# A change to a kernel

A Trainium2 kernel in raw Bass. Each change is traced through the code before it is run; then its result is given, and at the end why.

## The inputs

From the reference program:

~~~python
D_MODEL = 2048
BATCH = 1
SEQ = 512
DEPTH = 1
DEC_BATCH = 8
DEC_SEQ = 1
PAST_LEN = 1024
PAGE_SIZE = 128
MIX_WIDTH = D_MODEL
C_CONV = MIX_WIDTH // 2
N_HEADS = 8
HEAD_DIM = (MIX_WIDTH - C_CONV) // N_HEADS
ATTN_W = N_HEADS * HEAD_DIM
CONV_W = 31
N_IDX_HEADS = 16
D_IDX = 64
TOPK_MAX = 256
D_FF = 4 * D_MODEL
ROPE_THETA = 10000.0
EPS = 1e-6
Q_BLOCK = 128
IN_SPLITS = (C_CONV, 2 * C_CONV, 2 * C_CONV + ATTN_W, 2 * C_CONV + 2 * ATTN_W,
             2 * C_CONV + 3 * ATTN_W, 2 * C_CONV + 3 * ATTN_W + N_IDX_HEADS * D_IDX,
             2 * C_CONV + 3 * ATTN_W + N_IDX_HEADS * D_IDX + D_IDX)
D_IN = 2 * C_CONV + 3 * ATTN_W + N_IDX_HEADS * D_IDX + D_IDX + N_IDX_HEADS
kernel_name = 'hymba_conformer_dsa_step'
F32 = jnp.float32
_drawn_inputs = setup_inputs
def setup_inputs(seed: int = 0) -> dict:
    key = jax.random.key(seed)
    ks = iter(jax.random.split(key, 32))
    def nrm(shape, scale):
        return jax.random.normal(next(ks), shape, F32) * scale
    n_pages = PAST_LEN // PAGE_SIZE
    n_used = DEC_BATCH * n_pages
    n_pool = n_used + n_used // 4
    x_prompt = nrm((BATCH, SEQ, D_MODEL), 1.0)
    x_sample = nrm((DEC_BATCH, DEC_SEQ, D_MODEL), 1.0)
    cache_k = nrm((DEPTH, n_pool, PAGE_SIZE, N_HEADS, HEAD_DIM), 1.0)
    cache_v = nrm((DEPTH, n_pool, PAGE_SIZE, N_HEADS, HEAD_DIM), 1.0)
    cache_kidx = nrm((DEPTH, n_pool, PAGE_SIZE, D_IDX), 1.0)
    state_conv = nrm((DEPTH, DEC_BATCH, CONV_W - 1, C_CONV), 0.5)
    page_table = jax.random.permutation(next(ks), n_pool)[:n_used].reshape(DEC_BATCH, n_pages).astype(jnp.int32)
    c_prompt = nrm((BATCH, D_MODEL), 1.0)
    c_sample = nrm((DEC_BATCH, D_MODEL), 1.0)
    return {
        'x_prompt': x_prompt,
        'x_sample': x_sample,
        'cache_k': cache_k,
        'cache_v': cache_v,
        'cache_kidx': cache_kidx,
        'state_conv': state_conv,
        'page_table': page_table,
        'c_prompt': c_prompt,
        'c_sample': c_sample,
        'norm1_g': 1.0 + nrm((DEPTH, D_MODEL), 0.02),
        'w_ada': nrm((DEPTH, D_MODEL, 6 * D_MODEL), D_MODEL ** -0.5),
        'b_ada': nrm((DEPTH, 6 * D_MODEL), 0.02),
        'w_in': nrm((DEPTH, D_MODEL, D_IN), D_MODEL ** -0.5),
        'conv_w': nrm((DEPTH, CONV_W, C_CONV), CONV_W ** -0.5),
        'conv_b': nrm((DEPTH, C_CONV), 0.02),
        'conv_ln_g': 1.0 + nrm((DEPTH, C_CONV), 0.02),
        'conv_ln_b': nrm((DEPTH, C_CONV), 0.02),
        'w_out': nrm((DEPTH, MIX_WIDTH, D_MODEL), MIX_WIDTH ** -0.5),
        'norm2_g': 1.0 + nrm((DEPTH, D_MODEL), 0.02),
        'w_ff1': nrm((DEPTH, D_MODEL, D_FF), D_MODEL ** -0.5),
        'w_ff2': nrm((DEPTH, D_FF, D_MODEL), D_FF ** -0.5),
        'final_g': 1.0 + nrm((D_MODEL,), 0.02),
    }
def setup_inputs(seed=0):
    import zlib
    import numpy as np
    out = dict(_drawn_inputs(seed))
    spreads = {}
    factors = {'norm1_g': 2.83,
     'conv_b': 5.823,
     'conv_ln_g': 22.468,
     'conv_ln_b': 57.193,
     'norm2_g': 9.889,
     'final_g': 21.907}
    for name, (base, spread) in spreads.items():
        noise = np.random.default_rng([zlib.crc32(name.encode()), seed]).standard_normal(out[name].shape)
        drawn = base * np.exp(spread * noise) if base else spread * noise
        out[name] = __import__('jax').numpy.asarray(drawn.astype(out[name].dtype))
    for name, factor in factors.items():
        out[name] = (out[name] * factor).astype(out[name].dtype)
    return out
~~~

## The kernel

This version passes the check below. Parts that the changes do not touch are left out, as marked.

~~~python
import concourse.bass as bass
from concourse import mybir
F32 = mybir.dt.float32
F32R = mybir.dt.float32r
U32 = mybir.dt.uint32
I32 = mybir.dt.int32
ACT = mybir.ActivationFunctionType
ALU = mybir.AluOpType
AX = mybir.AxisListType.X
ds = bass.ds
P = 128
D = 2048
KT = D // P
NP = 512
NS = 8
N = NP + NS
NH = N // 2
QT = NP // P
C = 1024
CT = C // P
H = 8
HI = 16
DI = 64
W = 31
# ... lines 25 to 40 left out
KU = 4
RAW = 4
SPLIT = 8
T_QI, T_MISC, T_Q, T_K, T_V, T_CONV, T_OUT, T_FF = 0, 8, 9, 17, 25, 33, 49, 65
# ... lines 45 to 53 left out
def build(nc, a, o):
# ... lines 55 to 72 left out
    a_hi = keep("a_hi", [P, KT, N], F32R)
    a_lo = keep("a_lo", [P, KT, N], F32R)
# ... lines 75 to 83 left out
    cw = keep("cw", [P, CT, W + 1])
# ... lines 85 to 104 left out
    xT = sx("xT", [P, KT, N])
    stat = region(sx.here[0])
    rstd = stat("rstd", [P, N])
    sq = stat("sq", [P, 2, N])
    cwrow = at("cwrow", [W, C], F32, stat.here[0])
    t1 = stat("t1", [P, 2, N])
# ... lines 111 to 114 left out
    q = m0("q", [P, H, N])
    k = m0("k", [P, H, N])
    conv = m0("conv", [P, CT, N])
    qi = at("qi", [P, HI // 2, N], F32, X + 2 * 16640)
    sc = m0("sc", [P, 1280])
    wtok = m0("wtok", [P, QT, HI])
    vs = m0("vs", [P, H, NS])
# ... lines 122 to 130 left out
    rope = e0("rope", [P, 4, N])
    sw = e0("sw", [P, 2, N])
    kv = e0("kv", [P, 2, N])
    kiT = e0("kiT", [P, N])
    wiT = e0("wiT", [HI, N])
# ... lines 136 to 153 left out
    kg = l0("kg", [P, 2, C])
    vg = l0("vg", [P, 2, C])
    vh = l0("vh", [P, QT, P])
    pr = l0("pr", [P, 1280])
    qh = l0("qh", [P, N])
    qsb = l0("qsb", [P, H])
    u = l0("u", [P, W - 1 + NP])
    us = l0("us", [P, NS, W])
    ua = l0("ua", [P, N])
    sg = l0("sg", [P, N])
    ust = at("ust", [P, NS, W], F32, l0.here[0])
    acc = l0("acc", [P, 2, NP])
# ... lines 166 to 169 left out
    cwb = l0("cwb", [P, W + 1])
# ... lines 171 to 173 left out
    yb = l0("yb", [P, NS])
    yb2 = l0("yb2", [P, NS])
# ... lines 176 to 179 left out
    b_hi = at("b_hi", [P, FB, N], F32R, X)
    b_lo = at("b_lo", [P, FB, N], F32R, X + 16640)
# ... lines 182 to 186 left out
    ps = nc.alloc_psum_tensor("ps", [P, 8, 512], F32)
    xspill = nc.dram_tensor("xspill", [P, KT * N], F32).ap()
# ... lines 189 to 217 left out
    idx_ready, idx_tr, rows_ready, snew_ready = sem("idx_ready"), sem("idx_tr"), sem("rows_ready"), sem("snew_ready")
    qh_set, s_mm, p_max, p_exp, p_inv, p_ready, p_tr, pT_ready, pv_mm, pv_out = (
        sem("qh_set"), sem("s_mm"), sem("p_max"), sem("p_exp"), sem("p_inv"), sem("p_ready"), sem("p_tr"),
        sem("pT_ready"), sem("pv_mm"), sem("pv_out"))
    vh_in, st_in, kg_in, vg_in, ridx_set = sem("vh_in"), sem("st_in"), sem("kg_in"), sem("vg_in"), sem("ridx_set")
    qsb_set, qb_mm, km_done, sT_tr, s_max, s_exp, s_ready, sp_tr, pTs_ready, pvs_mm, pvs_out = (
        sem("qsb_set"), sem("qb_mm"), sem("km_done"), sem("sT_tr"), sem("s_max"), sem("s_exp"), sem("s_ready"),
        sem("sp_tr"), sem("pTs_ready"), sem("pvs_mm"), sem("pvs_out"))
    u_ready, u_staged, us_stated, u_stored, state_out = (
        sem("u_ready"), sem("u_staged"), sem("us_stated"), sem("u_stored"), sem("state_out"))
    u_zero, conv_done = sem("u_zero"), sem("conv_done")
# ... lines 229 to 244 left out
    def pick(t, i):
        return t[:, ds(i, 1), :].rearrange("p a n -> p (a n)")
    def pick2(t, i):
        return t[:, ds(i, 1), :].rearrange("p a (h n) -> p (a h) n", h=2)
# ... lines 249 to 253 left out
    w_out = a["w_out"].rearrange("l (u k p) n -> p (l u) k n", k=KU, p=P)
# ... lines 255 to 261 left out
    kv_out = [o["k_prompt"].rearrange("l b (t p) h d -> p (l b t) h d", p=P),
# ... lines 263 to 265 left out
    with nc.Block() as block:
        @block.sync
        def _(sp):
            sp.dma_start(crow[0:1, :], a["c_prompt"]).then_inc(c_in, 16)
            sp.dma_start(crow[1:9, :], a["c_sample"]).then_inc(c_in, 16)
            sp.dma_start(ident[:], a["const_ident"]).then_inc(ident_in, 16)
            at_row = 0
            for name, n in (("norm1_g", KT), ("norm2_g", KT), ("conv_b", CT), ("conv_ln_g", CT), ("conv_ln_b", CT)):
                sp.dma_start(vrow[at_row:at_row + n, :], a[name].rearrange("l (f p) -> (l f) p", p=P)).then_inc(vec_in, 16)
                at_row += n
            sp.dma_start(brow[0:96, :], a["b_ada"].rearrange("l (f p) -> (l f) p", p=P)).then_inc(vec_in, 16)
            sp.dma_start(cwrow[:, :], a["conv_w"].rearrange("l w c -> (l w) c")).then_inc(vec_in, 16)
            sp.dma_start(prow[:], a["page_table"].rearrange("(a b) p -> a (b p)", a=1)).then_inc(pt_in, 16)
            sp.dma_start(xrow[:], a["x_sample"].rearrange("b s d -> (b s) d")).then_inc(xs_in, 16)
            xp = a["x_prompt"].rearrange("b (t p) d -> p (b t) d", p=P)
            for t in range(QT):
                if t >= 2:
                    sp.wait_ge(x_tr, 4 * (t - 1))
                sp.dma_start(xtok[:, t % 2, :], xp[:, t, :]).then_inc(x_in[t % 2], 16)
            sp.dma_start(o["conv_sample"][0, :, 0:W - 2, :], a["state_conv"][0, :, 1:W - 1, :]).then_inc(state_out, 16)
            def load_ada(c):
                for g in range(4):
                    if not isinstance(c, int):
                        sp.wait_ge(ada_lo_done, 4 * (c - 1) + g + 1)
                    sp.dma_start(ada[:, g, :].rearrange("p (k n) -> p k n", k=4), w_ada[:, g, :, ds(c * 512, 512)]
                                 ).then_inc(ada_landed[g], 16)
            loop(sp, ADA_FIRST, load_ada)
            def load(G, src, waits=(0, 1, 2, 3)):
                for uu in range(4):
                    if (not isinstance(G, int) or G >= 1) and waits[uu] is not None:
                        sp.wait_ge(lo_done, 4 * (G - 1) + waits[uu] + 1)
                    sp.dma_start(raw[:, uu, :].rearrange("p (k m) -> p k m", k=KU), src(uu)).then_inc(raw_landed[uu], 16)
            def in_tile(T, col):
                load(T, lambda uu: w_in[:, uu, :, ds(col, P)])
            def ada_pair(c, e, n):
                for g in range(2):
                    if isinstance(n, int) and n == 0:
                        pass
                    elif isinstance(n, int) and n > 2 * ADA_OUT:
                        sp.wait_ge(ada_used, 4 * ADA_FIRST + 2 * (n - 1) + g + 1)
                    else:
                        sp.wait_ge(ada_lo_done, 4 * ADA_FIRST + 2 * (n - 1) + g + 1)
                    sp.dma_start(adl[:, g, :].rearrange("p (k n) -> p k n", k=4), w_ada[:, 2 * e + g, :, ds(c * 512, 512)]
                                 ).then_inc(adl_landed[g], 16)
            in_tile(0, 5120)
            in_tile(1, 5120 + P)
            sp.wait_ge(spilled, 16)
            sp.wait_ge(nlo_done, KT + 1)
            for i, name in enumerate(("const_cos", "const_sin", "const_icos", "const_isin")):
                sp.dma_start(rope[:, i, :], a[name]).then_inc(const_in, 16)
            sp.dma_start(caus[:], a["const_future"]).then_inc(const_in, 16)
            sp.dma_start(onehot[:], a["const_onehot"]).then_inc(const_in, 16)
            sp.dma_start(ptab[:], a["page_table"]).then_inc(const_in, 16)
            loop(sp, 6, lambda i: in_tile(T_QI + 2 + i, 5120 + (2 + i) * P), first=0)
            in_tile(T_MISC, MISC_COL)
            loop(sp, 24, lambda i: in_tile(T_Q + i, 2048 + i * P), first=0)
            def conv_tiles(j):
                in_tile(T_CONV + 2 * j, j * P)
# ... lines 324 to 345 stand in the diff
            def out_tiles(i):
                for e in range(2):
                    load(T_OUT + 2 + 2 * i + e, lambda uu: w_out[:, (uu + 2) % 4, :, ds((2 + 2 * i + e) * P, P)],
                         waits=(0, 2, None, 3))
                    ada_pair(ADA_FIRST + i + e, 1 - e, 2 * i + e + 1)
            loop(sp, KT // 2 - 1, out_tiles)
            def up_tile(b, i):
                load(T_FF + b * 16 + i, lambda uu: w_ff1[:, uu, :, ds((b * FB + i) * P, P)])
            def block_tiles(b, i0):
                with sp.Fori(i0, FB) as i:
                    up_tile(b, i)
                with sp.Fori(0, KT // 2) as i:
                    load(T_FF + b * 16 + 8 + i,
                         lambda uu: w_ff2[:, ds(b, 1), uu % 2, :, ds((2 * i + uu // 2) * P, P)].rearrange("p a k n -> p (a k) n"))
            up_tile(0, 0)
            ada_pair(ADA_FIRST + ADA_OUT - 1, 1, 2 * ADA_OUT - 1)
            up_tile(0, 1)
            for n in range(2 * ADA_GAP):
                ada_pair(ADA_FIRST + ADA_OUT + n // 2, n % 2, 2 * ADA_OUT + n)
            with sp.Fori(0, 1) as b:
                block_tiles(b, 2)
            with sp.Fori(1, BLOCKS) as b:
                block_tiles(b, 0)
            sp.wait_ge(state_out, 16)
        @block.gpsimd
        def _(pool):
            def split_lo(G, gp):
                for uu in range(4):
                    pool.wait_ge(hi_done, 4 * G + uu + 1)
                    nc.gpsimd.tensor_tensor(w_lo[:, 4 * gp + uu, :, :].rearrange("p k m -> p (k m)"), raw[:, uu, :],
                                            w_hi[:, 4 * gp + uu, :, :].rearrange("p k m -> p (k m)").bitcast(F32),
                                            ALU.subtract).then_inc(lo_done, 1)
            def split_pair(G, gp):
                split_lo(G, gp)
                split_lo(G + 1, 1 - gp)
            nc.gpsimd.memset(ones[:], 1.0).then_inc(ones_set, 1)
            pool.wait_ge(pt_in, 16)
            with pool.Fori(0, NS // 2) as m:
                for e in range(2):
                    for page in range(PAGES):
                        r = pool.value_load(prow[0:1, ds(m * (2 * PAGES) + e * PAGES + page, 1)], min_val=0,
                                            max_val=a["cache_kidx"].shape[1] - 1)
                        pool.dma_start(kraw[:, ds(m, 1), page, e, :].rearrange("p a d -> p (a d)"),
                                       kidx_pages[ds(r, 1)].rearrange("a s d -> s (a d)")).then_inc(kraw_in, 16)
            loop(pool, 17, lambda i: split_pair(2 * i, 0), first=0)
            split_lo(34, 0)
            def gathers(j):
                pool.wait_ge(rows_ready, 1)
                if not isinstance(j, int) or j > 0:
                    pool.wait_ge(km_done, j)
                    pool.wait_ge(vg_in, 32 * j)
                nc.gpsimd.tensor_copy(ridx[:], rows[:, :, ds(j, 1)].rearrange("p t a -> p (t a)")).then_inc(ridx_set, 1)
                pool.drain()
                for t in range(2):
                    nc.gpsimd.indirect_dma_start(kg[:, t, :], None, cache_k,
                                                 bass.IndirectOffsetOnAxis(ap=ridx[:, t:t + 1], axis=0)).then_inc(kg_in, 16)
                split_lo(T_CONV + 2 + 2 * j + 1, 0)
# ... lines 403 to 405 left out
                else:
                    pool.wait_ge(pvs_mm, j)
# ... lines 408 to 410 left out
            def conv_loop(j):
                split_lo(T_CONV + 2 + 2 * j, 1)
                gathers(j)
            loop(pool, CT, conv_loop)
            loop(pool, (U_ALL // 4 - 51) // 2, lambda i: split_pair(51 + 2 * i, 1), first=0)
        @block.scalar
        def _(act):
            def copy(out, in_):
                return nc.scalar.activation(out, in_, ACT.Copy)
            def split_hi(G, gp, which=range(4)):
                for uu in which:
                    act.wait_ge(raw_landed[uu], 16 * (G + 1))
                    if not isinstance(G, int) or G >= 2:
                        act.wait_ge(split_used, 4 * G + uu - 7)
                    copy(w_hi[:, 4 * gp + uu, :, :].rearrange("p k m -> p (k m)"), raw[:, uu, :]).then_inc(hi_done, 1)
# ... lines 426 to 441 left out
            def hs_split(n):
                act.wait_ge(hs_done, n)
                copy(a_hi[:, :, NP:N], hs[:]).then_inc(hs_hi, 1)
            def norm_hi(n, shift):
                for f in range(KT):
                    act.wait_ge(t1_done, KT * n + f + 1)
                    nc.scalar.activation(a_hi[:, f, 0:NP], t1[:, f % 2, 0:NP], ACT.Identity,
# ... lines 449 to 507 left out
            copy(qis[:].rearrange("p (m e) b -> p m e b", e=2)[:, :, 0, :], qi[0:DI, :, NP:N])
            copy(qis[:].rearrange("p (m e) b -> p m e b", e=2)[:, :, 1, :], qi[DI:P, :, NP:N]).then_inc(qis_set, 1)
# ... lines 510 to 522 left out
            def q_body(i):
                for e in range(2):
# ... lines 525 to 532 left out
                    copy(qisb[e * DI:(e + 1) * DI, e, :], qis[:, :, ds(b, 1)].rearrange("p h a -> p (h a)"))
                    copy(wib[:], wisel[:, ds(b, 1), :].rearrange("p a n -> p (a n)")).then_inc(qisb_set, 1)
# ... lines 535 to 541 left out
            def kv_flush(n, slot, out, out_s, h):
# ... lines 543 to 548 left out
                act.dma_start(out[:, :, ds(h, 1), :].rearrange("p t a d -> p t (a d)"),
                              kvst[:, slot, :].rearrange("p (t d) -> p t d", d=P)).then_inc(kv_stored[slot], 16)
                act.dma_start(out_s[:, ds(h, 1), :].rearrange("p a d -> p (a d)"), kvsts[:, slot, :]).then_inc(kv_stored[slot], 16)
            def k_body(i):
                for e in range(2):
                    n = 2 * i + e
                    T, tp = T_K + n, (T_K + e) % 2
                    if not (isinstance(i, int) and n == 0):
                        kv_flush(n - 1, 1 - e, kv_out[0], kvs_out[0], n - 1)
# ... lines 558 to 562 left out
            def v_body(i):
                for e in range(2):
                    n = 2 * i + e
                    T, tp = T_V + n, (T_V + e) % 2
                    if isinstance(i, int) and n == 0:
                        kv_flush(7, 1, kv_out[0], kvs_out[0], 7)
                    else:
                        kv_flush(8 + n - 1, 1 - e, kv_out[1], kvs_out[1], n - 1)
# ... lines 571 to 573 left out
                    copy(vs[:, ds(n, 1), :].rearrange("p a n -> p (a n)"),
# ... lines 575 to 577 left out
            def head_out(jj):
                act.wait_ge(pv_mm, jj + 1)
                copy(q[:, ds(jj, 1), 0:NP].rearrange("p a n -> p (a n)"), ps[:, 7, :]).then_inc(pv_out, 1)
# ... lines 581 to 586 left out
            def store_u(jj):
                copy(ost[0:W - 1, :], ps[0:W - 1, 7, 384:512])
                copy(ost[32:32 + NS, :], ps[0:NS, 5, 384:512]).then_inc(u_staged, 1)
                act.wait_ge(u_staged, jj + 1)
                act.dma_start(o["conv_prompt"].rearrange("l b w c -> (l b w) c")[:, ds(jj * P, P)], ost[0:W - 1, :]
                              ).then_inc(u_stored, 16)
                act.dma_start(o["conv_sample"].rearrange("l b w c -> b (l w) c")[:, W - 2, ds(jj * P, P)], ost[32:32 + NS, :]
                              ).then_inc(u_stored, 16)
            def conv_body(j):
                first = isinstance(j, int) and j == 0
                Ta, pa = T_CONV + 2 * j, T_CONV % 2
                if first:
                    kv_flush(15, 1, kv_out[1], kvs_out[1], 7)
                    act.wait_ge(idx_tr, 1)
# ... lines 601 to 607 left out
                copy(qsb[:], q[:, :, ds(NP + j, 1)].rearrange("p h a -> p (h a)")).then_inc(qsb_set, 1)
# ... lines 609 to 644 left out
            loop(act, CT, conv_body, first=2)
# ... lines 646 to 648 left out
            act.wait_ge(p_tr, CT + 1)
            act.wait_ge(u_stored, 32 * 7)
            store_u(7)
            act.wait_ge(pvs_out, NS)
            for h in range(H):
                copy(a_hi[:, CT + h, :], q[:, h, :]).then_inc(mhi, 1)
            for c in range(CT):
                act.wait_ge(csub, c + 1)
                act.wait_ge(sq_summed, KT + c - 1)
                nc.scalar.activation(sq[:, c % 2, :], conv[:, c, :], ACT.Square).then_inc(sq_done, 1)
            std(2)
            for c in range(CT):
# ... lines 661 to 663 left out
                nc.scalar.activation(t1[:, c % 2, :], conv[:, c, :], ACT.Sigmoid, scale=vec[:, 40 + c:41 + c],
                                     bias=vec[:, 48 + c:49 + c]).then_inc(csig_done, 1)
                if c >= 1:
                    act.wait_ge(mix_done, c)
                    copy(a_hi[:, c - 1, :], conv[:, c - 1, :]).then_inc(mhi, 1)
            act.wait_ge(mix_done, CT)
            copy(a_hi[:, CT - 1, :], conv[:, CT - 1, :]).then_inc(mhi, 1)
            act.wait_ge(u_stored, 32 * 8)
            act.wait_ge(u_ready, CT)
# ... lines 673 to 678 left out
            def out_body(i):
                for e in range(2):
                    T, tp = T_OUT + 2 * i + e, (T_OUT + e) % 2
# ... lines 682 to 692 left out
                    act.wait_ge(sq_summed, KT + CT + 2 * i + e - 1)
# ... lines 694 to 733 left out
        def _(dve):
# ... lines 735 to 746 left out
            V.tensor_copy(cw[:, :, 0:W], ps[:, 3, 0:CT * W].rearrange("p (c w) -> p c w", c=CT))
            dve.drain()
            V.tensor_copy(cw[:, :, W], vec[:, 32:40]).then_inc(vec_ready, 1)
# ... lines 750 to 755 left out
            V.tensor_copy(xT[:, :, NP:N], ps[:, 4, 0:KT * NS].rearrange("p (f n) -> p f n", f=KT)).then_inc(x_copied_dve, 1)
            def inv_std(n, width):
                dve.wait_ge(sq_summed, (KT, KT + CT, 2 * KT + CT)[n - 1])
                V.tensor_scalar(two(t1[:, 1, :]), ps[:, 6:8, 0:NH], 1.0 / width, EPS, ALU.mult, ALU.add).then_inc(var_done, 1)
# ... lines 760 to 766 left out
                V.scalar_tensor_tensor(rstd[:], sq[:, 0, :], 1.5, rstd[:], ALU.add, ALU.mult).then_inc(rstd_done, 1)
# ... lines 768 to 773 left out
            def mods(c, bank):
                dve.wait_ge(ada_tr, c + 1)
                parts = ps[:, bank, 0:72].rearrange("p (f n) -> p f n", f=4)
                V.tensor_copy(mod[:, ds(4 * c, 4), :], parts[:, :, 0:9])
                dve.drain()
                V.tensor_tensor(mod[:, ds(4 * c, 4), :], mod[:, ds(4 * c, 4), :], parts[:, :, 9:18], ALU.add).then_inc(mod_done, 1)
# ... lines 780 to 784 left out
            def add_bias(f0, f1):
                V.tensor_tensor(mod[:, f0:f1, :], mod[:, f0:f1, :], bada[:, f0:f1].unsqueeze(2).broadcast_to([P, f1 - f0, 9]), ALU.add)
                dve.drain()
            def gains(n):
                V.scalar_tensor_tensor(gain[:, n, :, :], mod[:, 16 + 48 * n:32 + 48 * n, :], 1.0,
                                       vec[:, 16 * n:16 * n + 16].unsqueeze(2).broadcast_to([P, KT, 9]), ALU.add, ALU.mult)
# ... lines 791 to 803 left out
            def normed(n, shift):
                V.tensor_tensor(hs[:], xT[:, :, NP:N], rstd[:, NP:N].unsqueeze(1).broadcast_to([P, KT, NS]), ALU.mult)
# ... lines 806 to 808 left out
                V.tensor_tensor(hs[:], hs[:], mod[:, shift:shift + KT, 1:9], ALU.add).then_inc(hs_done, 1)
                dve.drain()
                def scaled(f):
# ... lines 812 to 815 left out
                    V.scalar_tensor_tensor(t1[:, f % 2, 0:NP], xT[:, f, 0:NP], gain[:, n, f, 0:1], rstd[:, 0:NP],
                                           ALU.mult, ALU.mult).then_inc(t1_done, 1)
                def low(f):
                    dve.wait_ge(nhi_done, KT * n + f + 1)
                    V.scalar_tensor_tensor(a_lo[:, f, 0:NP], t1[:, f % 2, 0:NP], mod[:, shift + f, 0:1],
                                           a_hi[:, f, 0:NP].bitcast(F32), ALU.add, ALU.subtract).then_inc(nlo_done, 1)
                scaled(0)
                dve.wait_ge(hs_hi, n + 1)
                V.tensor_tensor(a_lo[:, :, NP:N], hs[:], a_hi[:, :, NP:N].bitcast(F32), ALU.subtract).then_inc(nlo_done, 1)
# ... lines 825 to 830 left out
            def rotate(T, tp, cos, out):
# ... lines 832 to 835 left out
                V.tensor_tensor(out, kv[:, tp, :], sw[:, tp, :], ALU.add).then_inc(free_dve, 1)
# ... lines 837 to 842 left out
            V.tensor_tensor(kiT[0:DI, :], kv[0:DI, 0, :], sw[0:DI, 0, :], ALU.add).then_inc(free_dve, 1)
            dve.wait_ge(qis_set, 1)
            V.tensor_tensor(pq[0:DI, :, :], qis[:], kiT[0:DI, NP:N].unsqueeze(1).broadcast_to([DI, HI, NS]), ALU.mult
# ... lines 846 to 849 left out
            V.tensor_tensor(wisel[:], onehot[:], wiT[:, NP:N].unsqueeze(1).broadcast_to([HI, NS, NS]), ALU.mult)
# ... lines 851 to 863 left out
            V.tensor_reduce(ssc[:, PAST:NK], nw[:], AX, ALU.add)
            off = [0, P, 3 * P, 6 * P]
            for n in range(3 * HI):
# ... lines 867 to 872 left out
                else:
                    V.scalar_tensor_tensor(s_t, rs[:, n % 2, 0:w], wtok[:, t, h:h + 1], s_t, ALU.mult, ALU.add
# ... lines 875 to 877 left out
            for t in range(1, QT):
                diag = sc[:, off[t] + t * P:off[t] + (t + 1) * P]
                V.tensor_tensor(diag, diag, caus[:], ALU.add)
# ... lines 881 to 890 left out
            def q_body(i):
                for e in range(2):
# ... lines 893 to 899 left out
                    else:
                        V.tensor_tensor(ssc[:, 0:512], ssc[:, 0:512], ps[0:NS, 6, :], ALU.add)
                        V.tensor_tensor(ssc[:, 512:1024], ssc[:, 512:1024], ps[0:NS, 7, :], ALU.add).then_inc(sadd, 1)
# ... lines 903 to 907 left out
            def top_rows(r):
# ... lines 909 to 913 left out
                V.tensor_copy(sidx[:, ds(r * 8, 8)], i8[:, 0, :])
# ... lines 915 to 934 left out
            V.scalar_tensor_tensor(fi[:, 1, :], fi[:, 0, :], -float(PAGE), sidx[:, 0:TOPS], ALU.mult, ALU.add)
            V.tensor_scalar(fi[:, 2, :], sidx[:, 0:TOPS], float(PAST), None, ALU.is_ge)
            for page in range(PAGES):
                V.tensor_scalar(fi[:, 3, :], fi[:, 0, :], float(page), ptf[:, page:page + 1], ALU.is_equal, ALU.mult)
                dve.drain()
                V.scalar_tensor_tensor(fi[:, 1, :], fi[:, 3, :], float(PAGE), fi[:, 1, :], ALU.mult, ALU.add)
                dve.drain()
            V.reduce_max(ssc[:, 0:1], fi[:, 2, :], AX)
            dve.wait_ge(k_copied, H)
            V.tensor_tensor(pq[:, 0:H, :], q[:, :, NP:N], k[:, :, NP:N], ALU.mult).then_inc(idx_ready, 1)
            dve.wait_ge(idx_tr, 1)
            V.tensor_copy(rows[:], ps[:, 6, 0:16].rearrange("p (t b) -> p t b", t=2)).then_inc(rows_ready, 1)
            V.tensor_scalar(smask[:], ps[:, 6, 16:32].rearrange("p (t b) -> p t b", t=2), MASKED, None, ALU.mult)
            V.tensor_scalar(snew[:], ps[0:H, 6, 40:48], -MASKED, MASKED, ALU.mult, ALU.add)
            dve.drain()
            V.scalar_tensor_tensor(snew[:], ps[0:H, 6, 32:40], SCALE, snew[:], ALU.mult, ALU.add).then_inc(snew_ready, 1)
            dve.wait_ge(kv_stored[0], 32 * 8)
            dve.wait_ge(kv_stored[1], 32 * 8)
            V.memset(u[:, 0:W - 1], 0.0).then_inc(u_zero, 1)
            dve.drain()
            def taps(k0, k1):
                for w in range(k0, k1):
                    if w < 2:
                        V.tensor_scalar(acc[:, w, :], u[:, w:w + NP], cwb[:, w:w + 1], None, ALU.mult)
                    else:
                        V.scalar_tensor_tensor(acc[:, w % 2, :], u[:, w:w + NP], cwb[:, w:w + 1], acc[:, w % 2, :],
                                               ALU.mult, ALU.add)
                    if w % 2:
                        dve.drain()
            def lag_scores(jj):
                dve.wait_ge(qb_mm, jj + 1)
                dve.wait_ge(kg_in, 32 * (jj + 1))
                for t in range(2):
                    V.tensor_tensor(kg[:, t, :], kg[:, t, :], ps[:, 4:6, :].rearrange("p a n -> p (a n)"), ALU.mult)
                V.tensor_copy(cwb[:], pick(cw, jj))
                dve.drain()
                V.tensor_reduce(sT[:], kg[:].rearrange("p t (h d) -> p t h d", h=H), AX, ALU.add)
                dve.drain()
                for t in range(2):
                    last = V.tensor_scalar(sT[:, t, :], sT[:, t, :], SCALE, smask[:, t, ds(jj, 1)], ALU.mult, ALU.add)
                last.then_inc(km_done, 1)
                taps(0, 10)
            def lag_softmax(jj):
                dve.wait_ge(sT_tr, jj + 1)
                V.tensor_copy(sm[:, 0:TOPS], ps[0:H, 6, 0:TOPS])
                V.tensor_copy(sm[:, TOPS:TOPS + 1], snew[:, ds(jj, 1)])
                dve.drain()
                V.reduce_max(ssm[:, 0:1], sm[:], AX)
                dve.drain()
                V.tensor_scalar(ssm[:, 1:2], ssm[:, 0:1], -1.0, None, ALU.mult).then_inc(s_max, 1)
            def lag_weights(jj):
                dve.wait_ge(s_exp, jj + 1)
                V.reciprocal(ssm[:, 3:4], ssm[:, 2:3])
                dve.drain()
                V.tensor_scalar(sm[:], sm[:], ssm[:, 3:4], None, ALU.mult)
# ... lines 990 to 996 stand in the diff
                dve.drain()
                V.tensor_tensor(ust[:], us[:], cwb[:, 0:W].unsqueeze(1).broadcast_to([P, NS, W]), ALU.mult)
                dve.drain()
# ... lines 1000 to 1010 stand in the diff
                    lag_scores(j - 1)
                    lag_softmax(j - 1)
                dve.wait_ge(s_mm, j + 1)
                if not first:
                    dve.wait_ge(pv_mm, j)
                where = [ps[:, 5, 384:512], ps[:, 7, 0:256], ps[:, 5, 0:384], ps[:, 4, :]]
                for t in range(QT):
                    lo, w = off[t], (t + 1) * P
                    V.scalar_tensor_tensor(pr[:, lo:lo + w], where[t], SCALE, sc[:, lo:lo + w], ALU.mult, ALU.add)
                dve.drain()
                for t in range(QT):
                    V.reduce_max(pm[:, t:t + 1], pr[:, off[t]:off[t] + (t + 1) * P], AX)
                dve.drain()
                V.tensor_scalar(pm[:, 4:8], pm[:, 0:4], -1.0, None, ALU.mult).then_inc(p_max, 1)
                if not first:
                    lag_weights(j - 1)
                    taps(10, 12)
                dve.wait_ge(p_exp, j + 1)
                V.reciprocal(pm[:, 12:16], pm[:, 8:12]).then_inc(p_inv, 1)
                if not first:
                    lag_rest(j - 1)
                dve.wait_ge(p_tr, j + 1)
                V.tensor_copy(us[:, :, 0:W - 1], ps[:, 6, 0:240].rearrange("p (b w) -> p b w", b=NS)).then_inc(us_stated, 1)
                dve.wait_ge(free_act, T_CONV - T_V + 2 * j + 2)
                V.tensor_tensor(u[:, W - 1:W - 1 + NP], ua[:, 0:NP], sg[:, 0:NP], ALU.mult)
                V.tensor_tensor(us[:, :, W - 1], ua[:, NP:N], sg[:, NP:N], ALU.mult).then_inc(u_ready, 1)
                dve.drain()
            loop(dve, CT, conv_body)
            lag_scores(7)
            lag_softmax(7)
            taps(10, 12)
            lag_weights(7)
            lag_rest(7)
            dve.drain()
            dve.wait_ge(p_tr, CT + 1)
            dve.wait_ge(mu_mm, 1)
            V.tensor_scalar(two(t1[:, 0, :]), ps[:, 6:8, 0:NH], 1.0 / C, None, ALU.mult)
            dve.drain()
            for c in range(CT):
                V.tensor_tensor(conv[:, c, :], conv[:, c, :], t1[:, 0, :], ALU.subtract).then_inc(csub, 1)
            for h in range(H):
                dve.wait_ge(mhi, h + 1)
                V.tensor_tensor(a_lo[:, CT + h, :], q[:, h, :], a_hi[:, CT + h, :].bitcast(F32), ALU.subtract).then_inc(mlo, 1)
            inv_std(2, C)
            def c_norm(c):
                V.tensor_tensor(conv[:, c, :], conv[:, c, :], rstd[:], ALU.mult).then_inc(cnorm, 1)
            def c_low(c):
                dve.wait_ge(mhi, H + c + 1)
                V.tensor_tensor(a_lo[:, c, :], conv[:, c, :], a_hi[:, c, :].bitcast(F32), ALU.subtract).then_inc(mlo, 1)
            c_norm(0)
            for c in range(CT):
                if c + 1 < CT:
                    c_norm(c + 1)
                dve.wait_ge(csig_done, c + 1)
                V.tensor_scalar(conv[:, c, :], conv[:, c, :], vec[:, 40 + c:41 + c], vec[:, 48 + c:49 + c], ALU.mult, ALU.add)
                dve.drain()
                V.tensor_tensor(conv[:, c, :], conv[:, c, :], t1[:, c % 2, :], ALU.mult).then_inc(mix_done, 1)
                if c >= 1:
                    c_low(c - 1)
            c_low(CT - 1)
            def residual(units, m, gate, tp):
# ... lines 1072 to 1074 left out
                g0 = mod[:, ds(gate + m, 1), 0:1].rearrange("p a n -> p (a n)")
                gs = mod[:, ds(gate + m, 1), 1:9].rearrange("p a n -> p (a n)")
                V.scalar_tensor_tensor(xm[:, 0:NH], acc_p[:, 0, :], g0, xm[:, 0:NH], ALU.mult, ALU.add)
                V.scalar_tensor_tensor(xm[:, NH:NP], acc_p[:, 1, 0:NP - NH], g0, xm[:, NH:NP], ALU.mult, ALU.add)
                V.tensor_tensor(hs[:, tp, :], acc_p[:, 1, NP - NH:NH], gs, ALU.mult).then_inc(free_dve, 1)
                dve.drain()
                V.tensor_tensor(xm[:, NP:N], xm[:, NP:N], hs[:, tp, :], ALU.add).then_inc(x_updated, 1)
# ... lines 1082 to 1090 left out
            def out_body(i):
                for e in range(2):
# ... lines 1093 to 1098 left out
                    residual(4 * (T_OUT + 2 * i + e + 1), 2 * i + e, 32, (T_OUT + e) % 2)
# ... lines 1100 to 1132 left out
            for t in range(QT + 1):
                n = P if t < QT else NS
                dve.wait_ge(f_sum, t + 1)
                V.tensor_scalar(fstat[0:n, t, 1:2], fstat[0:n, t, 0:1], 1.0 / D, EPS, ALU.mult, ALU.add).then_inc(f_var, 1)
# ... lines 1137 to 1141 left out
                V.tensor_scalar(fstat[0:n, t, 4:5], fstat[0:n, t, 4:5], fstat[0:n, t, 1:2], 1.5, ALU.mult, ALU.add)
# ... lines 1143 to 1150 left out
        def _(pe):
# ... lines 1152 to 1166 left out
            for c in range(CT):
                last = transpose(ps[:, 3, c * W:(c + 1) * W], cwrow[:, c * P:(c + 1) * P])
# ... lines 1169 to 1244 left out
            def halves(T, tp, gp, uu, kk, kt, x_hi, x_lo, start, stop, skip=0):
                whi, wlo = w_hi[:, 4 * gp + uu, kk, skip:P], w_lo[:, 4 * gp + uu, kk, skip:P]
# ... lines 1247 to 1251 left out
            def tile(T, tp, G, gp, free, mid=None, ada_part=None, skip=0, k0=0):
# ... lines 1253 to 1255 left out
                for uu in range(4):
                    if mids.get(uu) is not None:
                        mids[uu]()
                    if uu == 3 and ada_part is not None:
                        ada_part()
                    pe.wait_ge(lo_done, 4 * G + uu + 1)
                    for kk in range(4):
                        n = 4 * uu + kk
                        last = halves(T, tp, gp, uu, kk, (n + k0) % KT, a_hi, a_lo, n == 0, n == KT - 1, skip)
# ... lines 1265 to 1290 left out
            def qi_body(i):
                for e in range(2):
                    T = 2 * i + e
# ... lines 1294 to 1301 left out
            transpose(ps[0:NS, 5, 0:HI], wiT[:, NP:N])
# ... lines 1303 to 1305 left out
            transpose(ps[0:NS, 7, 0:DI], kiT[0:DI, NP:N]).then_inc(mt_tr, 1)
# ... lines 1307 to 1320 left out
            def q_body(i):
                for e in range(2):
# ... lines 1323 to 1325 left out
                    def dots():
# ... lines 1327 to 1333 left out
                        for c in range(2):
                            last = mm(ps[0:HI, 6 + c, :], qisb[:, e, :],
                                      kisT[:, ds(i, 1), c * 512:(c + 1) * 512].rearrange("p a n -> p (a n)"), start=True, stop=True)
# ... lines 1337 to 1344 left out
            def kv_transposes(n, slot_tp, ready):
# ... lines 1346 to 1350 left out
                transpose(ps[0:NS, 5, 0:P], kv[:, slot_tp, NP:N]).then_inc(kv_tr, 1)
# ... lines 1352 to 1380 left out
            def weighted_v(jj):
                pe.wait_ge(vh_in, 16 * (jj + 1))
                pe.wait_ge(pT_ready, jj + 1)
                for s in range(QT):
                    last = mm(ps[:, 7, s * P:512], vh[:, s, :], pr[:, p_at[s]:p_at[s] + (QT - s) * P], start=(s == 0),
                              stop=(s == QT - 1))
                last.then_inc(pv_mm, 1)
# ... lines 1388 to 1404 left out
            def row_output(jj):
# ... lines 1406 to 1408 left out
                if not isinstance(jj, int) or jj > 0:
                    pe.wait_ge(pvs_out, jj)
# ... lines 1411 to 1413 left out
                mm(ps[:, 6, 304:312], ones[0:H, :], dg[:], start=True, stop=True).then_inc(pvs_mm, 1)
            def u_transposes(jj):
                pe.wait_ge(ident_in, 16)
                pe.wait_ge(u_ready, jj + 1)
                transpose(ps[0:W - 1, 7, 384:512], u[:, NP:NP + W - 1])
                return transpose(ps[0:NS, 5, 384:512], us[:, :, W - 1])
            def conv_body(j):
                first = isinstance(j, int) and j == 0
                Ta, pa = T_CONV + 2 * j, T_CONV % 2
                if first:
                    tile(Ta, pa, Ta, pa, (free_act, Ta - 1 - T_V), mid=lambda: kv_transposes(15, 0, (free_act, 8)))
                else:
                    tile(Ta, pa, Ta, pa, (free_act, Ta - 1 - T_V),
                         mid={1: lambda: broadcast_q(j - 1), 2: lambda: weighted_v(j - 1)})
                    row_scores(j - 1)
                if first:
                    pe.wait_ge(idx_ready, 1)
                    pe.wait_ge(kv_staged, 16)
                    for i, what in enumerate((1, 2)):
                        for t in range(2):
                            transpose(ps[:, 6, 16 * i + 8 * t:16 * i + 8 * t + 8], fi[:, what, t * P:(t + 1) * P])
                    for b in range(NS):
                        mm(ps[0:H, 6, 32 + b:33 + b], pq[:, 0:H, b], ones[:, 0:1], start=True, stop=True)
                    mm(ps[0:H, 6, 40:48], ssc[:, 0:1].broadcast_to([NS, H]), ident[0:NS, 0:NS], start=True, stop=True
                       ).then_inc(idx_tr, 1)
                pe.wait_ge(qh_set, j + 1)
                if not first:
                    pe.wait_ge(km_done, j)
                    pe.wait_ge(pv_out, j)
                where = [ps[:, 5, 384:512], ps[:, 7, 0:256], ps[:, 5, 0:384], ps[:, 4, :]]
                for t in range(QT):
                    last = mm(where[t], qh[:, t * P:(t + 1) * P], k[:, ds(j, 1), 0:(t + 1) * P].rearrange("p a n -> p (a n)"),
                              start=True, stop=True)
                last.then_inc(s_mm, 1)
                tile(Ta + 1, 1 - pa, Ta + 1, 1 - pa, (free_act, Ta - T_V),
                     mid=None if first else {1: lambda: row_weights(j - 1), 3: lambda: row_output(j - 1)})
                pe.wait_ge(ident_in, 16)
                pe.wait_ge(st_in, 16 * (j + 1))
                if first:
                    pe.wait_ge(snew_ready, 1)
                else:
                    pe.wait_ge(pvs_out, j)
                for g in range(2):
                    transpose(ps[:, 6, 120 * g:120 * (g + 1)], st[:, g, :])
                pe.wait_ge(p_ready, j + 1)
                if not first:
                    u_transposes(j - 1)
                for s in range(QT):
                    for t in range(s, QT):
                        at_ = t * (t + 1) // 2 * P + s * P
                        out = {0: (4, 0), 1: (5, 0), 2: (7, 0), 3: (7, 256)}[s]
                        last = transpose(ps[:, out[0], out[1] + (t - s) * P:out[1] + (t - s + 1) * P], pr[:, at_:at_ + P])
                last.then_inc(p_tr, 1)
            loop(pe, CT, conv_body)
            broadcast_q(7)
            weighted_v(7)
            row_scores(7)
            row_weights(7)
            row_output(7)
            pe.wait_ge(pv_out, 8)
            pe.wait_ge(km_done, 8)
            u_transposes(7).then_inc(p_tr, 1)
            pe.wait_ge(pvs_out, NS)
            pe.wait_ge(u_staged, CT)
            for c in range(CT):
                for h in range(2):
                    last = mm(ps[:, 6 + h, 0:NH], ones[:], conv[:, c, h * NH:(h + 1) * NH], start=(c == 0), stop=(c == CT - 1))
            last.then_inc(mu_mm, 1)
            for c in range(CT):
                if c == 0:
                    pe.wait_ge(csub, 1)
                sum_squares(c, CT, c % 2, KT + c)
            def mixed(kt):
                pe.wait_ge(mlo, kt - CT + 1 if kt >= CT else H + kt + 1)
            two_tiles(T_OUT, [(free_act, T_OUT - T_V)], mixed, lambda T: ada_beside(0, T - T_OUT), k0=CT)
            def sum_squares_of(m, slot):
                pe.wait_ge(sq_done, KT + CT + m + 1)
                for h in range(2):
                    last = mm(ps[:, 6 + h, 0:NH], ones[:], sq[:, slot, h * NH:(h + 1) * NH],
                              start=isinstance(m, int) and m == 0, stop=isinstance(m, int) and m == KT - 1, skip_group_check=True)
                last.then_inc(sq_summed, 1)
            def out_body(i):
                for e in range(2):
                    m = 2 * i + e
                    T, tp = T_OUT + m, (T_OUT + e) % 2
                    def last_squares():
                        sum_squares_of(m - 2, e)
                        if e == 1:
                            late_tr(ADA_FIRST + i - 1)
                    tile(T, tp, T, tp, (free_dve, T_V + m - 1), mid=last_squares,
                         ada_part=lambda: ada_beside(i, e), k0=CT)
            out_body(1)
            with pe.Fori(2, KT // 2) as i:
                out_body(i)
            sum_squares_of(KT - 2, 0)
            sum_squares_of(KT - 1, 1)
            late_tr(23 - ADA_GAP)
            for c in range(24 - ADA_GAP, 24):
                if c == 23:
                    pe.wait_ge(var_done, 3)
                for g in range(4):
                    n = 2 * ADA_OUT + 2 * (c - 24 + ADA_GAP) + g // 2
                    pe.wait_ge(adl_landed[g % 2], 16 * (n + 1))
                    for kk in range(4):
                        last = mm(ps[0:18, 4 + 2 * (c - 22), :], cT[:, 4 * g + kk, :].bitcast(F32),
                                  adl[:, g % 2, kk * 512:(kk + 1) * 512], start=(g == 0 and kk == 0), stop=(g == 3 and kk == 3))
                    last.then_inc(ada_used, 1)
            def half_tile(T, tp, G, gp, u0, free, ready=None):
                pe.wait_ge(*free)
                for uu in (u0, u0 + 1):
                    pe.wait_ge(lo_done, 4 * G + uu + 1)
                    for kk in range(4):
                        kt = 4 * (uu - u0) + kk
                        if ready is not None:
                            ready(kt)
                        last = halves(T, tp, gp, uu, kk, kt, b_hi, b_lo, kt == 0, kt == FB - 1)
                    last.then_inc(split_used, 1)
            D0 = T_V + KT
            def block_body(b):
                first = isinstance(b, int)
                if first:
                    two_tiles(T_FF, [(free_dve, D0)], normed_ready(1), lambda T: late_tr(22 + T - T_FF))
                else:
# ... lines 1537 to 1567 left out
_OUTS = [("y_prompt", (1, NP, D)), ("y_sample", (NS, 1, D)), ("k_prompt", (1, 1, NP, H, P)), ("v_prompt", (1, 1, NP, H, P)),
         ("kidx_prompt", (1, 1, NP, DI)), ("conv_prompt", (1, 1, W - 1, C)), ("k_sample", (1, NS, 1, H, P)),
         ("v_sample", (1, NS, 1, H, P)), ("kidx_sample", (1, NS, 1, DI)), ("conv_sample", (1, NS, W - 1, C))]
def constants():
    import numpy as np
    pos = np.concatenate([np.arange(NP), np.full(NS, PAST)]).astype(np.float32)
# ... lines 1574 to 1601 left out
~~~

## The check

Each version is built for the chip and then run in the instruction-level simulator with its race detector on. The run must end, and the outputs must be finite and agree with the reference within bounds. A version can fail by a data race, a semaphore race, a deadlock, NaN or inf, wrong values, a read of memory that it has not written, or a refusal by the build. The simulator fills memory that was never written with NaN and refuses most reads of bytes that still belong to an earlier tile.

## Change 1, to the kernel above

~~~diff
--- before.py
+++ after.py
@@ -324,22 +324,25 @@
                 in_tile(T_CONV + 2 * j + 1, C + j * P)
             conv_tiles(0)
             def conv_loop(j):
+                last = isinstance(j, int) and j == CT - 1
+                if last:
+                    load(T_OUT, lambda uu: w_out[:, (uu + 2) % 4, :, 0:P])
+                else:
+                    in_tile(T_CONV + 2 * j + 2, (j + 1) * P)
                 if isinstance(j, int) and j == 0:
                     sp.wait_ge(kv_stored[0], 32 * 8)
                     sp.wait_ge(kv_stored[1], 32 * 8)
+                    sp.wait_ge(idx_tr, 1)
                 else:
-                    sp.wait_ge(pv_mm, j)
-                if isinstance(j, int) and j == 0:
-                    sp.wait_ge(idx_tr, 1)
-                sp.dma_start(vh[:], kv_out[1][:, :, ds(j, 1), :].rearrange("p t a d -> p t (a d)")).then_inc(vh_in, 16)
-                if not isinstance(j, int) or j > 0:
                     sp.wait_ge(p_tr, j)
                 sp.dma_start(st[:], state[:, :, ds(j * P, P)]).then_inc(st_in, 16)
-                if isinstance(j, int) and j == CT - 1:
-                    for i in range(2):
-                        load(T_OUT + i, lambda uu, i=i: w_out[:, (uu + 2) % 4, :, i * P:(i + 1) * P])
+                if not isinstance(j, int) or j > 0:
+                    sp.wait_ge(pv_mm, j)
+                sp.dma_start(vh[:], kv_out[1][:, :, ds(j, 1), :].rearrange("p t a d -> p t (a d)")).then_inc(vh_in, 16)
+                if last:
+                    load(T_OUT + 1, lambda uu: w_out[:, (uu + 2) % 4, :, P:2 * P])
                 else:
-                    conv_tiles(j + 1)
+                    in_tile(T_CONV + 2 * j + 3, C + (j + 1) * P)
             loop(sp, CT, conv_loop, last=1)
             sp.wait_ge(s_mm, H)
             ada_pair(ADA_FIRST, 0, 0)
@@ -990,7 +993,13 @@
                 dve.drain()
                 V.tensor_scalar(dg[:], ident[0:H, 0:H], sm[:, TOPS:TOPS + 1], None, ALU.mult).then_inc(s_ready, 1)
             def lag_rest(jj):
-                taps(12, W)
+                taps(12, 24)
+                dve.wait_ge(pvs_mm, jj + 1)
+                V.tensor_tensor(yb2[:], vs[:, :, ds(jj, 1)].rearrange("p h a -> p (h a)"), ps[:, 6, 304:312], ALU.mult)
+                dve.drain()
+                V.tensor_tensor(q[:, :, ds(NP + jj, 1)].rearrange("p h a -> p (h a)"), yb2[:], ps[:, 6, 288:296], ALU.add
+                                ).then_inc(pvs_out, 1)
+                taps(24, W)
                 dve.drain()
                 V.scalar_tensor_tensor(conv[:, ds(jj, 1), 0:NP].rearrange("p a n -> p (a n)"), acc[:, 0, :], cwb[:, W:W + 1],
                                        acc[:, 1, :], ALU.add, ALU.add)
@@ -1000,11 +1009,6 @@
                 V.tensor_reduce(yb[:], ust[:], AX, ALU.add)
                 dve.drain()
                 V.tensor_scalar(conv[:, ds(jj, 1), NP:N].rearrange("p a n -> p (a n)"), yb[:], cwb[:, W:W + 1], None, ALU.add)
-                dve.wait_ge(pvs_mm, jj + 1)
-                V.tensor_tensor(yb2[:], vs[:, :, ds(jj, 1)].rearrange("p h a -> p (h a)"), ps[:, 6, 304:312], ALU.mult)
-                dve.drain()
-                V.tensor_tensor(q[:, :, ds(NP + jj, 1)].rearrange("p h a -> p (h a)"), yb2[:], ps[:, 6, 288:296], ALU.add
-                                ).then_inc(pvs_out, 1)
             def conv_body(j):
                 first = isinstance(j, int) and j == 0
                 if not first:
~~~

### Trace

1. Diff, in order.
   - SP `conv_loop`: the first weight tile of the trip (tile 35+2j, or `T_OUT`=49 at j=7) moves ahead of the `st`/`vh` loads. `st` now comes before `vh`. `pv_mm` is waited on only before `vh`. The second tile (36+2j, or 50) stays last. This touches `raw`, `raw_landed`, `st`, `vh`, `st_in`, `vh_in`.
   - DVE `lag_rest`: `taps(12, W)` becomes `taps(12, 24)`, then the `pvs_mm` wait, the `yb2` product, the write to `q[:, :, NP+jj]` with `pvs_out`, then `taps(24, W)` and the conv writes. PSUM bank 6 columns 288:312 are read.
   - The end of `lag_rest` loses that same block, so its last instruction is now the sample write to `conv[:, jj, NP:N]`.

2. SP tile numbers. `T_CONV`=33. Trip 0 loads 35 and 36, trip 3 loads 41 and 42, trip 7 loads 49 and 50, which are `T_OUT` and `T_OUT + 1`. No tile is lost or doubled, and the columns `(j + 1) * P` and `C + (j + 1) * P` equal those of `conv_tiles(j + 1)`. The `T_OUT` lambdas name the same slices with `i` written out.

3. Does the earlier tile load overwrite `raw` too soon? `load` still does `sp.wait_ge(lo_done, 4 * (G - 1) + waits[uu] + 1)`. For G=35 the first quarter waits for 137, the first quarter of tile 34's low split. That split itself waits on `hi_done`, so both readers of `raw` have finished. The rule travels with the load.

4. Can SP now block itself, with `st(j)` and `vh(j)` behind the wait for tile 34+2j's low split? That tile is PE's `Ta + 1` in trip j. PE waits for its `lo_done` before `pe.wait_ge(st_in, 16 * (j + 1))`, and `vh(j)` is first read by `weighted_v(j)` in trip j+1. If that split depended on `st(j)` or `vh(j)` through PE, the order before the change could not have finished either: PE needs the split first. On Pool it is `split_lo(T_CONV + 2 + 2 * j + 1, 0)` of trip j-1, behind `km_done` j-1 and `vg_in` 32(j-1), both from earlier work. No cycle follows.

5. Does the remaining wait before the second tile close a cycle? `pv_mm` j needs PE tile 33+2j and `weighted_v(j-1)`, whose `vh_in` value 16j came from SP trip j-1. Tile 36+2j is not needed for it. At j=3, `pv_mm` 3 needs tile 39 and `vh(2)`, both already issued.

6. Buffers `st` and `vh`. The previous `st` is read by PE's bank 6 transposes, which precede the `p_tr` increment; the wait `p_tr` j covers them. The previous `vh` is read by `weighted_v(j-1)`, covered by `pv_mm` j. At j=0 the `kv_stored` waits (256 each) and `idx_tr` still stand before both loads, so the DRAM read of `kv_out[1]` is also ordered.

7. DVE: can the earlier `pvs_mm` wait deadlock? Between its new and old places lie `taps(24, W)`, the conv sum, the `ust` product, the `yb` reduction and the sample write. None has a `then_inc`, so no other engine can be waiting for something that the wait now delays.

8. Tap chain. `taps(12, 24)` ends at w=23, which drains, so w=24 reads a finished `acc[:, 0, :]`. `yb2` has a `dve.drain()` between write and read, and the q columns are not read by the remaining taps. The operands are the old ones: each instruction still has one PSUM tensor input.

9. Bank 6. `pvs_out` is attached to the second reader of 288:312, with the first reader drained before it. PE's `st` transposes into bank 6 wait `pvs_out`, and the taps now running beside them use SBUF operands only. This place closes on `.then_inc(pvs_out, 1)`.

10. Who else waits on `pvs_out`, and for what? ACT does `act.wait_ge(pvs_out, NS)` and copies `q`; the q columns are written by the instruction carrying the increment, so that holds. PE does, after its loop:
   `pe.wait_ge(pvs_out, NS)`, `pe.wait_ge(u_staged, CT)`, then `mm(ps[:, 6 + h, 0:NH], ones[:], conv[:, c, h * NH:(h + 1) * NH], ...)`.
   That is a read of `conv`, not of `q`. Before the change, `pvs_out` = 8 was the last instruction of `lag_rest(7)`, after both writes to `conv[:, 7, :]`, with drains between the prompt write and it. Now the eighth increment comes before `taps(24, W)`, before the prompt write `conv[:, ds(jj, 1), 0:NP]`, and before the sample write.

11. Does another edge order conv[7] before that matmul? After `lag_rest(7)` DVE has `dve.drain()`, `dve.wait_ge(p_tr, CT + 1)` and `dve.wait_ge(mu_mm, 1)`, none an increment. Its next increment is `csub`, after `mu_mm`, which PE raises at the end of these very matmuls. `p_tr` 9 is raised by PE itself in `u_transposes(7)`. `u_staged` 8 comes from ACT's `store_u(7)`, after `p_tr` 9 and `u_stored`. ACT lines 646-648 are left out, but ACT could not learn of the conv[7] write from any of them: DVE issues no increment after `pvs_out` 8 and before `csub`. `conv_done` is declared, yet no printed conv write carries it. DVE's drain orders only DVE.

12. Run of the end: DVE raises `pvs_out` to 8, then has seven taps of 512 columns, the sum and the sample work left. PE, once `u_staged` is 8, runs c=0 to 7; c=0..6 were written in earlier lags, ahead of a later `pvs_out`. For c=7 both halves read `conv[:, 7, :]` with the DVE write unordered. The Trainium skill's architecture page says that engines run in parallel and meet only through semaphores, so nothing else separates them.

13. Inner trips: conv[jj] for jj<7 has no reader inside the loop in the printed lines, so the early increment does no harm there.

14. Weighing. The SP reordering closes on its waits. The moved `pvs_out` also carried "conv of head 7 is written" to PE, and that edge is gone on every schedule. The values may come out wrong as well, as stale bytes in the mean, but the missing order is met first by the race detector. The forecast is a data race on `conv[:, 7, :]` between DVE's writes in `lag_rest(7)` and PE's sum matmuls.

Verdict before the run: it fails with a data race (chance of passing: 4 in 100).

### Result

The version failed with a data race.

~~~text
RaceCondition: Single-core race (core 0)
WRITE(conv_83) without proper synchronization with prior op READ(conv_83) which is PE instruction #5993, but this WRITE is only synchronized with PE instructions through #5976.
Prior Instruction I-8364 :  PE Matmult out=[dt.float32@ps_set+3072:[[4096, 128], [1, 260]]] in=[dt.float32@conv_83_set+3640:[[4160, 128], [1, 260]], dt.float32@ones_55_set:[[128, 128], [1, 128]]] start_tensor_calc=False stop_tensor_calc=True tile_size=(128, 128) tile_position=(0, 0) 
Current Instruction I-4500 : DVE TensorScalarPtr out=[dt.float32@conv_83_set+3640:[[4160, 128], [1, 512]]] in=[dt.float32@acc_129_set:[[1024, 128], [1, 512]], dt.float32@cwb_134_set+31:[[32, 128], [1, 1]], dt.float32@acc_129_set+512:[[1024, 128], [1, 512]]] op0=AluOpType.add reverse0=False op1=AluOpType.add reverse1=False apply_transpose=False is_tensor_scalar_addr=False is_scalar_tensor_tensor=True is_tensor_tensor_scan=False negate_second_output=False 
~~~

## Trying a fix

Steps 10 and 11 found this fault. The message's offset 3640 is 7 * 520, `conv[:, 7, :]`; PE #5993 reads it for the mean, while DVE's prompt write is synchronized only through PE #5976. The repair must signal both `conv` writes separately from the early `pvs_out`.

~~~diff
--- before.py
+++ after.py
@@ -227,4 +227,5 @@
         sem("u_ready"), sem("u_staged"), sem("us_stated"), sem("u_stored"), sem("state_out"))
     u_zero, conv_done = sem("u_zero"), sem("conv_done")
+    conv_written = sem("conv_written")
     mu_mm, csub, cnorm, csig_done, mix_done, mhi, mlo = (
         sem("mu_mm"), sem("csub"), sem("cnorm"), sem("csig_done"), sem("mix_done"), sem("mhi"), sem("mlo"))
@@ -1009,5 +1010,6 @@
                 V.tensor_reduce(yb[:], ust[:], AX, ALU.add)
                 dve.drain()
-                V.tensor_scalar(conv[:, ds(jj, 1), NP:N].rearrange("p a n -> p (a n)"), yb[:], cwb[:, W:W + 1], None, ALU.add)
+                V.tensor_scalar(conv[:, ds(jj, 1), NP:N].rearrange("p a n -> p (a n)"), yb[:], cwb[:, W:W + 1], None, ALU.add
+                                ).then_inc(conv_written, 1)
             def conv_body(j):
                 first = isinstance(j, int) and j == 0
@@ -1480,4 +1482,5 @@
             pe.wait_ge(pvs_out, NS)
             pe.wait_ge(u_staged, CT)
+            pe.wait_ge(conv_written, CT)
             for c in range(CT):
                 for h in range(2):
~~~

The last instruction of each `lag_rest` now raises a new semaphore, after drains that finish the prompt write. PE waits for all eight before the mean, so both column ranges are ordered. DVE needs only `pvs_mm` 8 there, which PE raised earlier, so no cycle appears. The early `pvs_out` stays. The risks are one more semaphore in an unseen total, and a left-out reader that relied on the old late `pvs_out`; both look small. Chance of passing: 88 in 100.

The patched version passed the check.

The run bears out that an increment behind both `conv` writes, waited for by PE before the mean, restores the missing order; the patched version was not run on a chip. The patch cures the fault and keeps both parts of the change. It gives up any overlap of the c=0 to 6 mean matmuls with the end of `lag_rest(7)`: the wait could stand inside PE's loop, before c=7.

## Why change 1 failed

The rule comes from the skill's architecture page: engines run in parallel and meet only through semaphores, so a read is ordered after another engine's write only if that write is finished before an increment that the reader waits for, directly or through a chain of waits. In the passing kernel `pvs_out` was raised at the end of `lag_rest`, behind both writes of `conv`, and so protected them as well as `q`.

On a chip PE could read unfinished conv values and spoil the mean, so harm is possible there too (not run).

The trace in hindsight. The forecast was right. Steps 10 to 12 decided it, and they hold. Step 8 holds too: w=22 wrote `acc[:, 0, :]`, and the drain after w=23 finished it before w=24 reads it.

Step 11 leaned on left-out ACT lines only to say that they could not help, and the result agrees: no hidden edge ordered the pair. The message shows the prompt write; the sample write was not reported, and is covered by the same increment. The patched version keeps the SP reordering and passed, so the closure in steps 2 to 6 stands under this check.

To carry over. When an increment is moved earlier within a block, list every wait on that semaphore and every buffer read or overwritten behind it, including buffers that the signalling engine still writes or reads after the new place; here `pvs_out` also told PE that `conv` was complete.
